# A change to a kernel

A Trainium2 kernel in raw Bass. Each change is traced through the code before it is run; then its result is given, and at the end why.

## The inputs

From the reference program:

~~~python
D_MODEL = 1024
BATCH = 1
SEQ = 512
DEPTH = 1
DEC_BATCH = 8
DEC_SEQ = 1
PAST_LEN = 4096
PAGE_SIZE = 128
DH = 64
HA = 8
KVA = 2
GA = HA // KVA
IDX_H = 4
IDX_D = 64
IDX_TOPK = 256
HB = 8
KVB = 2
GB = HB // KVB
CMP_LEN = 32
CMP_STRIDE = 16
CMP_HID = 64
SLC_LEN = 64
SLC_N = 16
WINDOW = 512
MEM_TOK = 256
HM = 4
DHM = 128
N_BUCKETS = 32
MAX_DIST = 128
N_KEYS = 128
N_EXPERTS = N_KEYS * N_KEYS
PEER_HEADS = 8
PEER_DK = 128
PEER_TOPK = 16
MIX_W = 512
N_BRANCH = 3
Q_BLOCK = 128
SLC_Q_BLOCK = 32
PEER_BLOCK = 128
EPS = 1e-6
IN_SPLITS = (('q_a', HA * DH), ('kv_a', KVA * 2 * DH), ('q_idx', IDX_H * IDX_D), ('w_idx', IDX_H), ('k_idx', IDX_D), ('q_b', HB * DH), ('kv_cmp', KVB * 2 * DH), ('kv_slc', KVB * 2 * DH), ('kv_win', KVB * 2 * DH), ('g_nsa', HB * 3), ('q_m', HM * DHM))
IN_W = sum(n for _, n in IN_SPLITS)
kernel_name = 'hybrid_dsa_nsa_mem_peer_step'
~~~

The reference program's inputs, by name, type and shape:

~~~text
x_prompt: float32 [1, 512, 1024]
x_sample: float32 [8, 1, 1024]
mem_prompt: float32 [1, 256, 1024]
cache_a_kv: float32 [320, 128, 2, 2, 64]
cache_a_kidx: float32 [320, 128, 64]
cache_cmp_kv: float32 [320, 128, 2, 2, 64]
cache_slc_kv: float32 [320, 128, 2, 2, 64]
cache_win_kv: float32 [8, 512, 2, 2, 64]
cache_mem_kv: float32 [8, 256, 4, 2, 128]
page_table: int32 [8, 32]
ln_mix: float32 [1024]
w_in: float32 [1024, 2908]
g_qa: float32 [64]
g_ka: float32 [64]
g_qb: float32 [64]
g_kcmp: float32 [64]
g_kslc: float32 [64]
g_kwin: float32 [64]
g_qm: float32 [128]
g_km: float32 [128]
rel_table: float32 [32, 16]
w_cmp1: float32 [2, 32, 64, 64]
w_cmp2: float32 [2, 64, 64]
cmp_pe: float32 [2, 32, 64]
ln_mem: float32 [1024]
w_mem_kv: float32 [1024, 1024]
w_gate: float32 [1024, 3072]
w_branch: float32 [3, 512, 1024]
w_out: float32 [1024, 1024]
ln_ffn: float32 [1024]
w_pq: float32 [1024, 1024]
sub_keys: float32 [2, 128, 64]
u_tab: float32 [16384, 1024]
v_tab: float32 [16384, 1024]
~~~

## The kernel

This version passes the check below. Parts that the changes do not touch are left out, as marked.

~~~python
import math
from contextlib import ExitStack, contextmanager
import numpy as np
import concourse.bass as bass
from concourse import mybir
F32 = mybir.dt.float32
U32 = mybir.dt.uint32
I32 = mybir.dt.int32
ALU = mybir.AluOpType
ACT = mybir.ActivationFunctionType
AX = mybir.AxisListType.X
P = 128
D = 1024
KD = D // P
NPOOL = 320
SEQ, DB, PAST, PAGE = 512, 8, 4096, 128
NPAGE = PAST // PAGE
TP = SEQ // P
NT = TP + 1
ROWS = [P] * TP + [DB]
NCOL = SEQ + DB
DH, HQ, KV, GRP = 64, 8, 2, 4
IH, TOPA_P, TOPA_S = 4, 128, 256
STRIDE, HID = 16, 64
NCH_S, NCH_P = PAST // STRIDE, SEQ // STRIDE
NCMP_S, NCMP_P = NCH_S - 1, NCH_P - 1
OCT = 8
BLK, NBLK, NSEL = 64, PAST // 64, 16
WIN, MEM, HM, DHM = 512, 256, 4, 128
NB = 32
HP, NKEY, PTOP = 8, 128, 16
EPS = 1e-6
# ... lines 33 to 35 left out
Q_B, KV_C, KV_S, KV_W, G_N, Q_M, IN_W = 1092, 1604, 1860, 2116, 2372, 2396, 2908
# ... lines 37 to 40 left out
    half = NB // 2
# ... lines 42 to 48 left out
        self.eng, self.sem, self.n = eng, sem, 0
# ... lines 50 to 55 left out
    def link(self, ins):
        self.need(self.put(ins))
FIRST_TILES = 2
RETRIEVE_HALF, RETRIEVE_NEXT, MERGE, TURN, LINEAR, NORM, RETRIEVE_LAST = 22, 40, 44, 4, 12, 9, 64
# ... lines 60 to 62 left out
CHUNK, LAG, AHEAD, SETTLE, RELOAD = 16, 24, 3, 4, 30
def adds_on_vector(n):
    step, m = n + LAG, n % (HP * PTOP)
# ... lines 66 to 82 left out
        take = {"tensor": block.tensor, "vector": block.vector, "scalar": block.scalar, "gpsimd": block.gpsimd, "sync": block.sync}[name]
        def program(f):
            @take
            def _(eng):
                for _ in f(eng) or ():
                    pass
# ... lines 89 to 100 left out
        self.ended, self.stages, self.before = ended, {name: [] for name in ENGINES}, 0
        self.now = {name: None for name in ENGINES}
        self.next_step = 0
        self.to_clear, self.live = [], []
    def stage(self, first, last, give_back, counted=True):
# ... lines 106 to 132 left out
        self.beside, self.first, self.last, self.taken = beside, first, last, 0
# ... lines 134 to 150 left out
        self.clears, self.beside.to_clear = self.beside.to_clear, []
# ... lines 152 to 162 left out
class Kernel:
    def __init__(self, nc, ins, outs, scratch):
        self.nc, self.i, self.o, self.s = nc, ins, outs, scratch
        self.beside = None
        self.ctx = ExitStack()
        self.live = []
    def sem(self, name):
        live = self.live if self.beside is None else self.beside.live
        live.append(self.nc.alloc_semaphore(name=name))
        return live[-1]
    def gather_sem(self, name):
        self.live.append(self.nc.alloc_semaphore(name=name))
# ... lines 175 to 178 left out
    def block(self, steps=1, apart=False):
# ... lines 180 to 189 left out
        steps = list(range(end)) + [10 ** 9]
        for lane in lanes:
# ... lines 192 to 194 left out
            def _(sp):
                for s in steps:
                    for lane in lanes:
                        lane.advance("sync", sp, s)
            @block.gpsimd
            def _(pool):
                for s in steps:
                    for lane in lanes:
                        lane.advance("gpsimd", pool, s)
            @block.tensor
            def _(pe):
                for s in steps:
                    for lane in lanes:
                        lane.advance("tensor", pe, s)
            @block.scalar
            def _(act):
                for s in steps:
                    for lane in lanes:
                        lane.advance("scalar", act, s)
            @block.vector
            def _(dve):
                for s in steps:
                    for lane in lanes:
                        lane.advance("vector", dve, s)
# ... lines 219 to 228 left out
    def sb(self, name, shape, dt=F32, ctx=None):
        return (ctx or self.ctx).enter_context(self.nc.sbuf_tensor(name, shape, dt))
    def ps(self, name, shape, ctx, dt=F32):
        return ctx.enter_context(self.nc.psum_tensor(name, shape, dt))
    def constants(self):
        nc, i = self.nc, self.i
        self.ident = self.sb("ident", [P, P])
        self.eps = self.sb("eps", [P, 1])
        self.g64 = self.sb("g64", [P, 6, DH])
        self.g128 = self.sb("g128", [P, 2, DHM])
        ident = self.ident
# ... lines 240 to 242 left out
            def _(pool):
                pool.memset(ident[:], 0.0).then_inc(zero_done, 1)
                pool.memset(self.eps[:], EPS)
                pool.wait_ge(zero_done, 1)
                pool.affine_select(out=ident[:], in_=ident[:], compare_op=ALU.not_equal, fill=1.0, base=0,
                                   pattern=[[-1, P]], channel_multiplier=1).then_inc(ident_done, 1)
    def gains(self):
        i, g64, g128 = self.i, self.g64, self.g128
# ... lines 251 to 253 left out
            def _(sp):
                for n, name in enumerate(("g_qa", "g_ka", "g_qb", "g_kcmp", "g_kslc", "g_kwin")):
                    sp.dma_start(g64[:, n, :], i[name].partition_broadcast(P)).then_inc(gains_in, 16)
                for n, name in enumerate(("g_qm", "g_km")):
                    sp.dma_start(g128[:, n, :], i[name].partition_broadcast(P)).then_inc(gains_in, 16)
            @block.vector
            def _(dve):
                yield 1.0
                dve.wait_ge(gains_in, 8 * 16)
                dve.tensor_scalar_mul(g64[:, 0, :], g64[:, 0, :], -DH ** -0.5).then_inc(scaled, 1)
                dve.tensor_scalar_mul(g64[:, 2, :], g64[:, 2, :], -DH ** -0.5).then_inc(scaled, 1)
    def norm_rows(self, tag, load, gain, rows, out_t, keep=None, space=None, steps=NORM):
        nc, ident = self.nc, self.ident
        nt = len(rows)
        ctx = ExitStack()
        with ctx:
# ... lines 270 to 280 left out
            g_in, sq_done, chain, xn_done, tr_done, out_done, junk_done = (
# ... lines 282 to 284 left out
            with self.block(steps) as block:
                @block.sync
                def _(sp):
                    if from_dram:
                        for t, r in enumerate(rows):
                            sp.dma_start(x[:r, t, :], load[t]).then_inc(x_in[t], 16)
                    sp.dma_start(gb[:], gain.partition_broadcast(P)).then_inc(g_in, 16)
# ... lines 292 to 326 left out
                def _(pe):
                    for t, r in enumerate(rows):
                        yield at(t, 0.6)
                        pe.wait_ge(xn_done, t + 1)
                        for half in range(2):
                            u = 2 * t + half
                            if u >= 2:
                                pe.wait_ge(out_done, u - 1)
                            for k in range(4):
# ... lines 336 to 341 stand in the diff
        chunks = [(c, min(step, width - c)) for c in range(0, width, step)]
        ctx = ExitStack()
        with ctx:
            w = loaded[0] if loaded else space if space is not None else self.sb(f"{tag}_w", [P, 2, KD, step], F32, ctx)
            w = w if isinstance(w, list) else [w[:, b] for b in range(2)]
            acc = self.ps(f"{tag}_acc", [P, 4, 512], ctx)
            w_in = [self.sem(f"{tag}_w_in{b}") for b in range(2)] if loaded is None else loaded[1]
            mm_done, even_out, odd_out, also_done = (self.sem(f"{tag}_{n}") for n in ("mm", "even_out", "odd_out", "also"))
            units = [(j, t) for j in range(len(chunks)) for t in range(nt)]
            U = len(units)
            with self.block(steps) as block:
                @block.sync
                def _(sp):
# ... lines 355 to 359 left out
                    for count, dst, src, sem in ahead:
                        sp.wait_ge(mm_done, count)
# ... lines 362 to 389 left out
                def _(act):
                    if add is None:
                        yield from evacuate(act, 0, lambda e, o, p, t, c0, n: e.copy(o, p), even_out)
# ... lines 393 to 403 left out
    def norm_heads(self, tag, x, rows, groups, space=None, steps=1, after=None):
        nc = self.nc
        heads = sum(g[1] for g in groups)
        ctx = ExitStack()
# ... lines 408 to 410 left out
            chain, sums_done, root_done = (self.sem(f"{tag}_{n}") for n in ("chain", "sums", "root"))
# ... lines 412 to 443 left out
                def _(act):
                    yield 0.45
                    act.wait_ge(sums_done, 1)
                    act.activation(ss[:], ss[:], ACT.Sqrt).then_inc(root_done, 1)
    def transposes(self, tag, batches, steps=TURN, waits=(), store=None):
        nc, ident = self.nc, self.ident
        ctx = ExitStack()
# ... lines 451 to 480 left out
                def _(act):
                    for u in range(0, len(batches), 2):
                        yield min(1.0, 0.8 * (u + 1.2) / n_batch)
                        act.wait_ge(tr_done, u + 1)
                        act.copy(batches[u][0], bank(u)).then_inc(act_out, 1)
                @block.vector
                def _(dve):
                    for u in range(1, len(batches), 2):
                        yield min(1.0, 0.8 * (u + 1.2) / n_batch)
                        dve.wait_ge(tr_done, u + 1)
                        dve.tensor_copy(batches[u][0], bank(u)).then_inc(dve_out, 1)
# ... lines 492 to 495 left out
            def _(sp):
                with self.nc.allow_non_contiguous_dma(reason="small rows"):
                    for dst, src in pairs:
                        sp.dma_start(dst, src).then_inc(done, 16)
                sp.wait_ge(done, 16 * len(pairs))
    def build(self):
        nc, i, o = self.nc, self.i, self.o
        with self.ctx:
# ... lines 504 to 506 left out
            xT = self.sb("xn_t", [P, KD, NCOL])
            self.xT = xT
            xs = self.xs = [i["x_prompt"][0, P * t:P * t + P, :] for t in range(TP)] + [i["x_sample"][:, 0, :]]
# ... lines 510 to 520 left out
    def attention(self, ctx):
# ... lines 522 to 524 left out
        self.ht = self.sb("heads_t", [P, N_SLOT, SEQ], F32, ctx)
# ... lines 526 to 529 left out
        self.vals = self.sb("values", [P, NT, 3, KV, DH], F32, ctx)
# ... lines 531 to 534 left out
        self.kcp_t = self.sb("cmp_kp_t", [P, KV, NCH_P], F32, ctx)
        self.vc = self.sb("cmp_v", [P, DB, 2, KV, DH], F32, ctx)
        self.vcp = self.sb("cmp_vp", [NCH_P, KV, DH], F32, ctx)
        self.cmp_peh = self.sb("cmp_peh", [P, 1], F32, ctx)
        self.sample_constants(ctx)
        mt = MEM // P
        late = self.o_rest.rearrange("p a b -> p (a b)")
        self.mkv = late[:, :mt * HM * 2 * DHM].rearrange("p (t w) -> p t w", t=mt)
# ... lines 543 to 547 left out
        tmp = ExitStack()
# ... lines 549 to 552 left out
        h, self.xf_prompt = (self.heads_space(TP * D * n, [TP, D]) for n in (1, 0))
        self.finish_prompt("fp", 0, FIRST_TILES, h[:, :FIRST_TILES], self.o_first)
        tmp.close()
        self.recycle()
        self.prompt_experts()
# ... lines 558 to 593 stand in the diff
                pairs.append((o[name + "_p"][0, P * t:P * t + P], pr[:, t, c0:c0 + w]))
            if name != "win_kv":
                pairs.append((o[name + "_s"][:, 0], pr[:DB, TP, c0:c0 + w]))
        pairs.append((o["win_kv_s"][:, WIN - 1], pr[:DB, TP, KV_W:KV_W + 256]))
        pairs.append((o["win_kv_s"][:, 0:WIN - 1], i["cache_win_kv"][:, 1:WIN]))
        self.turn_heads(self.keep_rows(pairs))
    def project_heads(self, pr):
        i, g64, g128 = self.i, self.g64, self.g128
# ... lines 602 to 610 left out
        words = self.vals[:].rearrange("p a b c d -> p (a b c d)")
        sq, first, sums = words[:, :512], 512, []
        for _, _, groups in chunks:
            nh = sum(g[1] for g in groups)
            sums.append(words[:, first:first + NT * nh].rearrange("p (t h) -> p t h", h=nh))
            first += NT * nh
# ... lines 617 to 625 stand in the diff
                c0, nh, stride, size, _ = group
                return pr[:ROWS[t], t, c0:c0 + nh * stride].rearrange("p (h s) -> p h s", s=stride)[:, :, :size]
# ... lines 628 to 635 stand in the diff
                        if j >= 2:
                            yield (j - 1) / nj
                            sp.wait_ge(mm_done, (j - 1) * NT)
                        sp.dma_start(w[:, j % 2, :, :n], i["w_in"][:, c0:c0 + n].rearrange("(k p) n -> p k n", p=P)).then_inc(w_in[j % 2], 16)
                @block.tensor
                def _(pe):
                    for u, (j, t) in enumerate(units):
                        n, r = chunks[j][1], ROWS[t]
# ... lines 644 to 653 stand in the diff
                def _(act):
                    def root(j):
                        act.wait_ge(sums_done, j + 1)
                        act.activation(sums[j], sums[j], ACT.Sqrt).then_inc(root_done, 1)
                    for u, (j, t) in enumerate(units):
                        yield min(1.0, (u + 1.2) / U)
                        if u % 2 == 0:
                            dst, src = place(u)
                            act.wait_ge(mm_done, u + 1)
                            act.copy(dst, src).then_inc(even_out, 1)
# ... lines 664 to 667 left out
                def _(dve):
                    c = Chain(dve, chain)
                    def add_squares(j, t):
                        u, r, h = NT * j + t, ROWS[t], 0
                        if u % 2 == 0:
                            dve.wait_ge(even_out, u // 2 + 1)
                        else:
                            dve.wait_ge(odd_out, u // 2 + 1)
                        for group in chunks[j][2]:
                            v, nh, size = view(t, group), group[1], group[3]
# ... lines 678 to 687 left out
                    def scale(j, t):
                        r, h = ROWS[t], 0
                        for group in chunks[j][2]:
                            v, nh, size, gain = view(t, group), group[1], group[3], group[4]
# ... lines 692 to 714 left out
    def keep_rows(self, pairs):
        pr, vals, w_idx, g_nsa = self.pr, self.vals, self.w_idx, self.g_nsa
        less, ident8, self.less_done = self.less, self.ident[:DB, :DB], self.sem("less_done")
        s, gates_out, gates_in = self.s, self.sem("gates_out"), self.sem("gates_in")
        kept, gated, own_chain, new_rows = self.sem("values_kept"), self.sem("gates_done"), self.sem("own_chain"), self.stores("new_rows")
        ctx = ExitStack()
        with ctx:
            prod = self.sb("own_prod", [DB, IH, DH], F32, ctx)
            dots = self.sb("own_dots", [DB, IH], F32, ctx)
            def store(sp):
                with self.nc.allow_non_contiguous_dma(reason="small rows"):
# ... lines 726 to 728 left out
                    sp.wait_ge(gated, NT)
                    sp.wait_ge(kept, 4 * NT)
# ... lines 731 to 735 left out
                    yield 1.0
                    sp.wait_ge(gates_in, 16)
                    sp.wait_ge(new_rows, 16 * len(pairs))
# ... lines 739 to 744 stand in the diff
                            pool.tensor_copy(vals[:r, t, n], src).then_inc(kept, 1)
                        pool.tensor_copy(w_idx[:r, t, :], pr[:r, t, W_I:W_I + IH]).then_inc(kept, 1)
                @block.scalar
                def _(act):
                    for t, r in enumerate(ROWS):
                        act.activation(g_nsa[:r, t, :], pr[:r, t, G_N:G_N + 3 * HQ], ACT.Sigmoid).then_inc(gated, 1)
                @block.vector
                def _(dve):
# ... lines 753 to 760 left out
                    dve.tensor_scalar(less[:], ident8, -1.0, None, ALU.mult).then_inc(self.less_done, 1)
        return store
    def memory_rows(self, ss):
        i, o, mkv = self.i, self.o, self.mkv
        mt = MEM // P
        words = self.ht[:].rearrange("p a b -> p (a b)")
        early = self.o_first.rearrange("p a b -> p (a b)")
        def space(first, shape):
            size = shape[0] * shape[1]
            return words[:, first:first + size].rearrange("p (a b) -> p a b", b=shape[1])
        mem_t, x, xn = space(0, [KD, MEM]), space(KD * MEM, [mt, D]), space(KD * MEM + mt * D, [mt, D])
# ... lines 772 to 783 stand in the diff
        i, s = self.i, self.s
        nt = PAST // P + 1
        width, NBANK = nt * P, 4
        words = self.ht[:].rearrange("p a b -> p (a b)")
        dist_i = self.o_all[:NB, :width].bitcast(I32)
        dist, hot = words[:NB, :width], words[:NB, width:2 * width]
        at = 2 * width
        flat = words[:, at:at + nt * 16]
        by_head = words[:16, at + nt * 16:at + nt * 16 + 1024].rearrange("p (a b) -> p a b", b=512)
        at = at + nt * 16 + 1024
# ... lines 794 to 798 left out
        ctx = ExitStack()
        with ctx:
            ps = self.ps("bias_ps", [P, NBANK, 512], ctx)
            loaded, iota_done, hot_done, rep_done, mm, out, chain, stored, *row_stored = (
                self.sem(f"bias_{n}") for n in ("loaded", "iota", "hot", "rep", "mm", "out", "chain", "stored", "row_even", "row_odd"))
# ... lines 804 to 809 stand in the diff
                    sp.wait_ge(out, 5)
                    sp.dma_start(s["bias_back"], back).then_inc(stored, 16)
                    sp.dma_start(s["bias_pos"][:nt * P].rearrange("(t p) h -> p t h", p=P), flat.rearrange("p (t h) -> p t h", h=16)).then_inc(stored, 16)
# ... lines 813 to 817 left out
                    sp.wait_ge(stored, 32)
                    for sem in row_stored:
# ... lines 820 to 825 stand in the diff
                    c = Chain(dve, chain)
                    yield 0.1
# ... lines 828 to 838 left out
                    dve.sem_inc(hot_done, 1)
# ... lines 840 to 843 left out
                    dve.sem_inc(out, 1)
# ... lines 845 to 892 left out
    def turn_heads(self, store):
        pr, ht, ident, less = self.pr, self.ht, self.ident, self.less
        batches = []
        for t, r in enumerate(ROWS):
            row = pr[:r, t, :]
            if t < TP:
                keys = [row[:, c0 + 128 * g:c0 + 128 * g + DH] for c0 in (KV_A, KV_S, KV_W) for g in range(KV)] + [row[:, K_I:K_I + DH]]
                srcs = [row[:, c:c + P] for c0 in (Q_A, Q_B, Q_M) for c in range(c0, c0 + 512, P)]
                srcs += [(k, ident) for k in keys]
                srcs += [row[:, Q_I:Q_I + P], row[:, Q_I + P:Q_I + 2 * P]]
            else:
                srcs = [row[:, Q_M + P * h:Q_M + P * h + P] for h in range(HM)]
            dst = ht[:, :, P * t:P * t + P] if t < TP else self.qm_t
# ... lines 906 to 918 stand in the diff
        i = self.i
        w1 = [x.rearrange("p (r n) -> p r n", n=P) for x in self.compressed_space()]
        w2, pe_t = self.cmp_w2, self.cmp_pe
        zeroed, weights_in = self.sem("cw_zeroed"), self.sem("cw_weights_in")
        self.cmp_weights_in = weights_in
        with self.block(2) as block:
            @block.gpsimd
            def _(pool):
                for n in range(2):
                    pool.memset(w1[n], 0.0).then_inc(zeroed, 1)
                pool.memset(w2[:], 0.0).then_inc(zeroed, 1)
            @block.sync
            def _(sp):
                with self.nc.allow_non_contiguous_dma(reason="positional rows"):
                    sp.wait_ge(zeroed, 3)
                    for c in range(2):
                        half = slice(DH * c, DH * c + DH)
                        for n in range(2):
                            sp.dma_start(w1[n][half, :, half], i["w_cmp1"][c, STRIDE * n:STRIDE * n + STRIDE].rearrange("r d h -> d r h")).then_inc(weights_in, 16)
                        sp.dma_start(pe_t[half, :], i["cmp_pe"][c].rearrange("r d -> d r")).then_inc(weights_in, 16)
                        sp.dma_start(w2[half, half], i["w_cmp2"][c]).then_inc(weights_in, 16)
    def positional_sum(self):
        w1 = [x.rearrange("p (r n) -> p r n", n=P) for x in self.compressed_space()]
        pe_t, peh = self.cmp_pe, self.cmp_peh
        peh_mm, peh_done = self.sem("cw_peh_mm"), self.sem("cw_peh")
        with self.nc.psum_tensor("cw_ps", [P, 512], F32) as pp, self.block(8) as block:
            @block.tensor
            def _(pe):
                pe.wait_ge(self.cmp_weights_in, 8 * 16)
                for k in range(2 * STRIDE):
                    if k % 4 == 0:
                        yield 0.9 * k / (2 * STRIDE)
                    last = pe.matmul(pp[:, 0:1], w1[k // STRIDE][:, k % STRIDE, :], pe_t[:, k:k + 1], start=(k == 0), stop=(k == 2 * STRIDE - 1))
                last.then_inc(peh_mm, 1)
            @block.vector
            def _(dve):
# ... lines 955 to 1023 stand in the diff
        kc_t, vc, peh = self.kc_t, self.vc, self.cmp_peh
        NBUF, HALF = 3, NCH_S // 2
        PAIRS = STRIDE // 2
        tmp = ExitStack()
        with tmp:
            w2 = self.sb("cs_w2", [P, P], F32, tmp)
# ... lines 1030 to 1032 left out
            hid = self.sb("cs_hid", [P, KV, NCH_S], F32, tmp)
            kn = self.sb("cs_kn", [P, 2, KV, DH], F32, tmp)
            sq = self.sb("cs_sq", [P, 2, KV, DH], F32, tmp)
            ss = self.sb("cs_ss", [P, 2 * KV], F32, tmp)
            pp = self.ps("cs_pp", [P, 2, 512], tmp)
            hp = self.ps("cs_hp", [P, 2, 512], tmp)
            op = self.ps("cs_op", [P, 2, KV, 2, DH], tmp)
            kt = self.ps("cs_kt", [P, 512], tmp)
            (weights_in, table_in, zeroed, chain, part_mm, part_act, part_dve, hid_mm, hid_done, out_mm, out_v, kn_done, root_done, sq_sum,
             kt_mm, kt_out) = (self.sem(f"cs_{n}") for n in (
# ... lines 1043 to 1051 left out
                def _(dve):
                    dve.memset(w2[:], 0.0).then_inc(zeroed, 1)
# ... lines 1054 to 1218 left out
        ctx = ExitStack()
# ... lines 1220 to 1224 left out
    def bias_of(self, head, first, count, step=1):
        last = SEQ - 1 - first
        return self.bias_t[:, head, last - step * (count - 1):last + 1:step][:, ::-1]
    def select_prompt(self):
        nc, ht, w_idx, mask = self.nc, self.ht, self.w_idx, self.mask_a
        ctx = ExitStack()
# ... lines 1231 to 1239 left out
                def _(sp):
                    for n in (2, 3, 0, 1):
                        sp.dma_start(self.bias_t[:, 4 * n:4 * n + 4, :], bass.AP(self.s["bias_back"].tensor, 1 + 640 * 4 * n, [[1, P], [640, 4], [1, SEQ]])).then_inc(bias_in, 16)
# ... lines 1243 to 1300 left out
        nc, ht, ident = self.nc, self.ht, self.ident
        ctx = ExitStack()
# ... lines 1303 to 1417 left out
                def _(sp):
                    sp.dma_start(self.first_w[:], self.i["w_gate"][:, :512].rearrange("(k p) n -> p k n", p=P)).then_inc(self.first_w_in, 16)
                @block.gpsimd
                def _(pool):
                    pool.wait_ge(o_done, n_mem // 2)
                    for t in range(FIRST_TILES, TP):
                        pool.tensor_copy(self.o_cols(t)[:, 8:8 + HM, :], late_m[:, t - FIRST_TILES]).then_inc(late_done, 1)
                    pool.wait_ge(late_done, TP - FIRST_TILES)
# ... lines 1426 to 1494 left out
        ctx = ExitStack()
# ... lines 1496 to 1515 left out
        words = self.ht[:].rearrange("p a b -> p (a b)")
# ... lines 1517 to 1522 left out
        loaded, made, chain = self.sem("sc_loaded"), self.sem("sc_made"), self.sem("sc_chain")
        with self.block(3) as block:
            @block.sync
            def _(sp):
                sp.dma_start(pages_i, bass.AP(i["page_table"].tensor, 0, [[0, P], [1, DB * NPAGE]])).then_inc(loaded, 16)
                with nc.allow_non_contiguous_dma(reason="the table of pages"):
                    for q in range(16):
                        src = bass.AP(i["page_table"].tensor, q, [[0, 8], [16, 2 * DB]])
                        sp.dma_start(page_of[8 * q:8 * q + 8, :], src).then_inc(loaded, 16)
# ... lines 1532 to 1534 left out
                def link(ins):
                    nonlocal n
                    n += 1
                    ins.then_inc(made, 1)
                    pool.wait_ge(made, n)
# ... lines 1540 to 1563 left out
    def attend_samples(self, tag, nk, q0, keys, values, waits=(), keys_t=None, bias_t=None, bias=None, own=None, own_bias=0, gate=None,
                       prob=None, add=False, out0=0,
                       steps=20, scoring=0.4):
        nc, ident, qs = self.nc, self.ident, self.qs_t
        BH = DB * HQ
# ... lines 1569 to 1572 left out
        ctx = ExitStack()
# ... lines 1574 to 1739 left out
    def sample_dsa(self):
        nc, i, s = self.nc, self.i, self.s
        ctx = ExitStack()
        with ctx:
# ... lines 1744 to 1753 left out
            chain, was_new, old_self, new_self = (self.sem(f"da_{n}") for n in ("chain", "was_new", "old_self", "new_self"))
# ... lines 1755 to 1758 left out
            with nc.psum_tensor("da_h_ps", [P, 512], F32) as h_ps, self.block() as block:
# ... lines 1760 to 1776 left out
                def _(pe):
                    pe.wait_ge(was_new, 1)
                    pe.matmul(h_ps[:DB * HQ, :2 * DB], ones[:], is_new[:], start=True, stop=True).then_inc(new_self, 1)
# ... lines 1780 to 1785 left out
                def _(dve):
                    dve.tensor_copy(self.own_mask[:], own_saved[:]).then_inc(restored, 1)
# ... lines 1788 to 1802 left out
        nc, i, s, ident = self.nc, self.i, self.s, self.ident
        ctx = ExitStack()
# ... lines 1805 to 1819 left out
                def _(sp):
                    sp.dma_start(w[:].rearrange("p b h -> p (b h)"), bass.AP(s["w8"].tensor, 0, [[0, P], [1, DB * IH]])).then_inc(w_in, 16)
                    sp.wait_ge(sum_done, NU)
                    sp.dma_start(s["score"].rearrange("b (h c t) -> c (b h) t", h=2, t=STRIDE), sc[:]).then_inc(stored, 16)
                    sp.wait_ge(stored, 16)
# ... lines 1825 to 1898 left out
        ctx = ExitStack()
# ... lines 1900 to 1960 left out
                def _(pool):
                    pool.iota(grid_i[:], pattern=[[1, P]], base=1024, channel_multiplier=-1).then_inc(iota_done, 1)
                    pool.iota(col_i[:], pattern=[[P, 2], [0, DB]], base=0, channel_multiplier=1).then_inc(iota_done, 1)
                    pool.iota(seg_i[:], pattern=[[0, 1]], base=0, channel_multiplier=1).then_inc(iota_done, 1)
# ... lines 1965 to 2075 left out
        ctx = ExitStack()
# ... lines 2077 to 2097 left out
                def _(dve):
                    dve.memset(bias[:, BLK * (NSLOT - 1):], NEG).then_inc(dropped, 1)
# ... lines 2100 to 2106 left out
        ctx = ExitStack()
# ... lines 2108 to 2130 left out
                def _(sp):
                    sp.dma_start(pages_i[:], bass.AP(self.i["page_table"].tensor, 0, [[NPAGE, DB], [0, KV], [1, NPAGE]])).then_inc(pages_in, 16)
# ... lines 2133 to 2191 left out
        ctx = ExitStack()
# ... lines 2193 to 2201 left out
        nc, i, ident = self.nc, self.i, self.ident
        ctx = ExitStack()
        mt, BH = MEM // P, DB * HM
# ... lines 2205 to 2252 left out
                def _(act):
                    yield after(2.5)
                    act.wait_ge(soft_in, 1)
                    act.activation(pr[:], pr[:], ACT.Exp, bias=mx[:], scale=DHM ** -0.5, accum_out=sm[:]).then_inc(exp_done, 1)
# ... lines 2257 to 2279 left out
    def finish_rows(self, tag, x_t, o_t, rows, load_x, h, xf, save=(), ahead=False, extra=(), early=False):
        nt, i = len(rows), self.i
        t_view = o_t[:, :KD]
        tmp = ExitStack()
# ... lines 2284 to 2322 left out
        words = self.ht[:].rearrange("p a b -> p (a b)")
        return words[:, first:first + shape[0] * shape[1]].rearrange("p (a b) -> p a b", b=shape[1])
    def prompt_experts(self):
        ctx = ExitStack()
# ... lines 2327 to 2382 left out
    def merge(self, tag, xT, oT, rows, mixed, also, depth=2, ahead=(), weights=None, after=()):
        nc, i = self.nc, self.i
        nt = len(rows)
        ctx = ExitStack()
# ... lines 2387 to 2468 left out
    def retrieval(self, tag, q_t, rows, ctx, keys, idx_done, t0=0, halves=False):
        nc, i, ident = self.nc, self.i, self.ident
# ... lines 2471 to 2484 left out
        ss = self.sb(f"{tag}_pk_sum", [P, HP], F32, ctx)
        s_ps = self.ps(f"{tag}_pk_s_ps", [P, 4, 4, NKEY], ctx)
        mm, out_done, taken, tile_done, chain, diff_done, exp_done = (self.sem(f"{tag}_{n}") for n in (
            "mm", "out", "taken", "tile", "chain", "diff", "exp"))
# ... lines 2489 to 2593 left out
            def _(sp):
                sp.dma_start(part["keys_t"][:], i["sub_keys"]).then_inc(keys_in, 16)
            @block.tensor
            def _(pe):
                pe.wait_ge(keys_in, 16)
                part["scores"](pe, 0)
            @block.scalar
            def _(act):
                part["keep"](act, 0)
                part["soft"](act, 0, heads)
            @block.vector
            def _(dve):
                for _ in part["pick"](dve, 0, heads):
                    pass
                part["gate"](dve, 0, heads)
# ... lines 2609 to 2612 left out
            def _(act):
                yield 1.0
                part["soft"](act, 0, heads)
            @block.vector
            def _(dve):
                for m, _ in enumerate(part["pick"](dve, 0, heads)):
                    yield min(m / STEPS, 1.0)
                part["gate"](dve, 0, heads)
# ... lines 2621 to 2624 left out
            def _(pe):
                for n in range(n_rest):
                    yield n / n_rest
                    part["scores"](pe, tile + n)
            @block.scalar
            def _(act):
                for n in range(n_rest):
                    yield n / n_rest
                    part["keep"](act, tile + n)
                    yield (n + 1) / n_rest
                    part["soft"](act, tile + n)
            @block.vector
            def _(dve):
                for n in range(n_rest):
                    for m, _ in enumerate(part["pick"](dve, tile + n)):
                        yield min(n + m / STEPS, n + 1) / n_rest
                    yield (n + 1) / n_rest
                    part["gate"](dve, tile + n)
    def mix_prompt(self, idx, gate, dots, coef, u, v, x, y, diag, y_ps, chosen, beside, merged):
        nc, i, ident, o = self.nc, self.i, self.ident, self.o
# ... lines 2645 to 2771 left out
            def _(sp):
                beside.advance("sync", sp, 10 ** 9)
    def expert_samples(self, y, xf, keys_t, iota_f):
        nc, i, ident = self.nc, self.i, self.ident
        N, HALF, AT = PTOP // 2, P // 2, P + DB
        ctx = ExitStack()
# ... lines 2778 to 2954 left out
    for name, shape in _OUTS:
        outs[name] = nc.dram_tensor(f"out_{name}", shape, _mybir.dt.float32, kind="ExternalOutput").ap()
    for name, shape in _SCRATCH:
# ... lines 2958 to 2961 left out
    for name, shape in _OUTS:
# ... lines 2963 to 2966 left out
~~~

## The check

Each version is built for the chip and then run in the instruction-level simulator with its race detector on. The run must end, and the outputs must be finite and agree with the reference within bounds. A version can fail by a data race, a semaphore race, a deadlock, NaN or inf, wrong values, a read of memory that it has not written, or a refusal by the build. The simulator fills memory that was never written with NaN and refuses most reads of bytes that still belong to an earlier tile.

## Change 1, to the kernel above

~~~diff
--- before.py
+++ after.py
@@ -336,6 +336,7 @@
                                 c0 = (4 * half + k) * P
                                 last = pe.transpose(tr[:, half, k, :r], xn[:r, t, c0:c0 + P], ident[:r, :r])
                             last.then_inc(tr_done, 1)
+        return out_done
     def linear(self, tag, xt, rows, weights, width, out, add=None, also=(), loaded=None, space=None, step=512, steps=LINEAR, ahead=()):
         nc = self.nc
         nt = len(rows)
@@ -558,36 +559,53 @@
         self.recycle()
     def prepare(self, ctx):
         i = self.i
-        tables, rows = self.lanes = Beside(self.sem("tables_ended")), Beside(self.sem("rows_ended"))
+        lane = {name: Beside(self.sem(f"{name}_ended")) for name in ("tables", "rows", "first")}
+        tables, rows, first = self.lanes = lane["tables"], lane["rows"], lane["first"]
         self.cmp_w2 = self.sb("cmp_w2", [P, P], F32, ctx)
         self.cmp_pe = self.sb("cmp_pe_t", [P, 2 * STRIDE], F32, ctx)
-        mem_ss = self.sb("mem_ss", [P, 8], F32, ctx)
         self.less = self.sb("less_ident", [DB, DB], F32, ctx)
+        small = self.sb("norm_sums", [P, 8 + NT], F32, ctx)
+        words, late = (x.rearrange("p a b -> p (a b)") for x in (self.ht[:], self.o_rest))
+        def rows_of(first):
+            return words[:, first:first + NT * D].rearrange("p (a b) -> p a b", b=D)
+        banks = ExitStack()
+        with banks:
+            banks.enter_context(self.nc.psum_tensor("bank_pad", [P, 4, 512], F32))
+            self.beside = first
+            with ExitStack():
+                self.mixed_in = self.norm_rows("mix", self.xs, i["ln_mix"], ROWS, self.xT, steps=12,
+                                               space=(rows_of(0), rows_of(NT * D), late[:, :D], late[:, D:2 * D], small[:, 8:]))
+            turned = self.ps("ct_ps", [P, 512], banks)
+            hidden = self.ps("cp_ps", [P, 512], banks)
+            self.beside = rows
+            rows.next_step = 5
+            self.project(ctx, first)
         self.beside = tables
+        tables.next_step = 1
         self.gains()
         self.gains_ready = tables.before
         self.load_compress_weights()
+        tables.next_step = 13
         self.bias_tables()
         self.positional_sum()
         self.weights_ready = tables.before
-        self.memory_rows(mem_ss)
+        self.memory_rows(small[:, :8])
         self.fill_constants()
         self.heads_free = tables.before
+        self.beside = first
+        first.next_step = 45
+        self.compress_prompt(turned, hidden)
+        self.compressed = first.before
         self.beside = rows
-        with self.nc.psum_tensor("lane_banks", [P, 4, 512], F32):
-            tmp = ExitStack()
-            with tmp:
-                self.norm_rows("mix", self.xs, i["ln_mix"], ROWS, self.xT, steps=12)
-            tmp = ExitStack()
-            with tmp:
-                self.project(tmp)
-            self.compress_prompt()
+        with self.nc.psum_tensor("bank_pad_2", [P, 4, 512], F32):
+            self.store_and_turn()
         self.beside = None
-        self.run_lanes((tables, rows))
-    def project(self, ctx):
-        nc, i, o = self.nc, self.i, self.o
+        self.run_lanes((first, tables, rows))
+    def project(self, ctx, first):
         pr = self.pr = self.sb("proj", [P, NT, IN_W], F32, ctx)
         self.project_heads(pr)
+    def store_and_turn(self):
+        i, o, pr = self.i, self.o, self.pr
         pairs = []
         for name, c0, w in (("a_kv", KV_A, 256), ("a_kidx", K_I, 64), ("cmp_kv", KV_C, 256), ("slc_kv", KV_S, 256), ("win_kv", KV_W, 256)):
             for t in range(TP):
@@ -617,9 +635,10 @@
         ctx = ExitStack()
         with ctx:
             w = self.sb("in_w", [P, 2, KD, 512], F32, ctx)
-            acc = self.ps("in_acc", [P, 4, 512], ctx)
+            acc = self.ps("in_acc", [P, 2, 512], ctx)
             w_in = [self.sem(f"in_w_in{b}") for b in range(2)]
             mm_done, even_out, odd_out, chain, sums_done, root_done = (self.sem(f"in_{n}") for n in ("mm", "even_out", "odd_out", "chain", "sums", "root"))
+            self.first_group = (even_out, 3), (odd_out, 2)
             units = [(j, t) for j in range(nj) for t in range(NT)]
             U = len(units)
             def view(t, group):
@@ -628,8 +647,8 @@
             def place(u):
                 c0, n, _ = chunks[units[u][0]]
                 t = units[u][1]
-                return pr[:ROWS[t], t, c0:c0 + n], acc[:ROWS[t], u % 4, :n]
-            with self.block(60) as block:
+                return pr[:ROWS[t], t, c0:c0 + n], acc[:ROWS[t], u % 2, :n]
+            with self.block(62) as block:
                 @block.sync
                 def _(sp):
                     for j, (c0, n, _) in enumerate(chunks):
@@ -644,10 +663,12 @@
                         yield u / U
                         if t == 0:
                             pe.wait_ge(w_in[j % 2], 16 * (j // 2 + 1))
-                        if u >= 4:
-                            pe.wait_ge((even_out, odd_out)[u % 2], (u - 4) // 2 + 1)
+                        if j == 0:
+                            pe.wait_ge(self.mixed_in, 2 * t + 2)
+                        if u >= 2:
+                            pe.wait_ge((even_out, odd_out)[u % 2], (u - 2) // 2 + 1)
                         for k in range(KD):
-                            last = pe.matmul(acc[:r, u % 4, :n], self.xT[:, k, P * t:P * t + r], w[:, j % 2, k, :n],
+                            last = pe.matmul(acc[:r, u % 2, :n], self.xT[:, k, P * t:P * t + r], w[:, j % 2, k, :n],
                                              start=(k == 0), stop=(k == KD - 1))
                         last.then_inc(mm_done, 1)
                 @block.scalar
@@ -739,6 +760,7 @@
             with self.block(4, apart=True) as block:
                 @block.gpsimd
                 def _(pool):
+                    pool.wait_ge(self.lanes[2].ended, self.compressed)
                     for t, r in enumerate(ROWS):
                         for n, c0 in enumerate((KV_A, KV_S, KV_W)):
                             src = pr[:r, t, c0:c0 + 256].rearrange("p (g s) -> p g s", g=KV)[:, :, DH:]
@@ -772,12 +794,12 @@
         first = KD * MEM + 2 * mt * D
         w = words[:, first:first + 2 * KD * 256].rearrange("p (b k n) -> p b k n", b=2, n=256)
         self.norm_rows("mem", [i["mem_prompt"][0, P * t:P * t + P, :] for t in range(mt)], i["ln_mem"], [P] * mt, mem_t,
-                       space=(x, xn, early[:, :D], early[:, D:2 * D], ss[:, :mt]), steps=8)
-        self.linear("mem_kv", mem_t, [P] * mt, i["w_mem_kv"], HM * 2 * DHM, mkv, space=w, step=256, steps=16)
+                       space=(x, xn, early[:, :D], early[:, D:2 * D], ss[:, :mt]), steps=6)
+        self.linear("mem_kv", mem_t, [P] * mt, i["w_mem_kv"], HM * 2 * DHM, mkv, space=w, step=256, steps=12)
         self.norm_heads("mem_heads", mkv, [P] * mt, [(0, HM, 2 * DHM, DHM, self.g128[:, 1, :])],
-                        space=(early[:, :512], early[:, D:D + mt * HM].rearrange("p (t h) -> p t h", h=HM)), steps=6)
+                        space=(early[:, :512], early[:, D:D + mt * HM].rearrange("p (t h) -> p t h", h=HM)), steps=4)
         self.transposes("mem_k", [(self.km_t[:, 0:4, P * t:P * t + P],
-                                   [mkv[:, t, 2 * DHM * h:2 * DHM * h + DHM] for h in range(HM)]) for t in range(mt)])
+                                   [mkv[:, t, 2 * DHM * h:2 * DHM * h + DHM] for h in range(HM)]) for t in range(mt)], steps=2)
         self.copies("mem_rows", [(o["mem_kv_p"][0, P * t:P * t + P, :], mkv[:, t, :]) for t in range(mt)],
                     self.stores("mem_rows"))
     def bias_tables(self):
@@ -804,6 +826,7 @@
             with self.block(16) as block:
                 @block.sync
                 def _(sp):
+                    sp.wait_ge(self.mixed_in, 2 * NT)
                     sp.dma_start(bounds, i["bounds"]).then_inc(loaded, 16)
                     sp.dma_start(table, i["rel_table"]).then_inc(loaded, 16)
                     yield 0.5
@@ -820,6 +843,7 @@
                         sp.wait_ge(sem, 8 * NROW)
                 @block.gpsimd
                 def _(pool):
+                    pool.wait_ge(self.mixed_in, 2 * NT)
                     pool.iota(dist_i, pattern=[[-1, width]], base=PAST, channel_multiplier=0).then_inc(iota_done, 1)
                 @block.vector
                 def _(dve):
@@ -906,13 +930,11 @@
             for n in range(0, len(srcs), 4):
                 m = min(4, len(srcs) - n)
                 batches.append((dst[:, n:n + m, :], srcs[n:n + m]))
-            if t < TP:
-                batches.append((self.cmp_rows_t()[:, :, P * t:P * t + P], [row[:, KV_C + 2 * DH * g:KV_C + 2 * DH * (g + 1)] for g in range(KV)]))
         row = pr[:DB, TP, :]
         batches.append((self.qs_t[:], [(row[:, c0 + DH * h:c0 + DH * (h + 1)], less) for c0 in (Q_A, Q_B) for h in range(HQ)]))
         batches.append((self.qi_t[:], [(row[:, Q_I + DH * h:Q_I + DH * (h + 1)], ident) for h in range(IH)]))
         batches.append((self.ks_t[:], [row[:, c0 + 128 * g:c0 + 128 * g + DH] for c0 in (KV_A, KV_S, KV_W) for g in range(KV)]))
-        self.transposes("turn", batches, steps=12, waits=[(self.lanes[0].ended, self.heads_free), (self.less_done, 1)], store=store)
+        self.transposes("turn", batches, steps=12, waits=[(self.lanes[0].ended, self.heads_free), (self.lanes[2].ended, self.compressed), (self.less_done, 1)], store=store)
     def cmp_rows_t(self):
         return self.o_first.rearrange("p a b -> p (a b)")[:, 2 * D:].rearrange("p (g n) -> p g n", g=KV)
     def load_compress_weights(self):
@@ -955,69 +977,94 @@
                 yield 1.0
                 dve.wait_ge(peh_mm, 1)
                 dve.tensor_copy(peh[:], pp[:, 0:1]).then_inc(peh_done, 1)
-    def compress_prompt(self):
-        ident = self.ident
+    def compress_prompt(self, turned, ps):
+        ident, pr = self.ident, self.pr
         kcp_t, vcp, peh, w2 = self.kcp_t, self.vcp, self.cmp_peh, self.cmp_w2
         w1 = [x.rearrange("p (r n) -> p r n", n=P) for x in self.compressed_space()]
         ct, n = self.cmp_rows_t(), NCMP_P
-        ctx = ExitStack()
-        with ctx:
-            hid = self.sb("cp_hid", [P, KV, NCH_P], F32, ctx)
-            kn = self.sb("cp_kn", [NCH_P, KV, DH], F32, ctx)
-            sq = self.sb("cp_sq", [NCH_P, KV, DH], F32, ctx)
-            ss = self.sb("cp_ss", [NCH_P, KV], F32, ctx)
-            kdup = self.sb("cp_kdup", [NCH_P, KV, 2, DH], F32, ctx)
-            hp = self.ps("cp_hp", [P, 512], ctx)
-            op = self.ps("cp_op", [P, KV, 2, DH], ctx)
-            kt = self.ps("cp_kt", [P, 512], ctx)
-            chain, hid_mm, hid_done, out_mm, kn_done, root_done, sq_sum, kt_mm = (self.sem(f"cp_{x}") for x in (
-                "chain", "hid_mm", "hid", "out_mm", "kn", "root", "sq_sum", "kt_mm"))
-            tables = self.lanes[0]
-            with self.block(8) as block:
-                @block.tensor
-                def _(pe):
-                    pe.wait_ge(tables.ended, self.weights_ready)
-                    for j in range(2):
-                        for r in range(STRIDE):
-                            k = STRIDE * j + r
-                            last = pe.matmul(hp[:, :KV * n].rearrange("p (g n) -> p g n", g=KV), w1[j][:, r, :],
-                                             ct[:, :, k:k + STRIDE * (n - 1) + 1:STRIDE], start=(k == 0), stop=(k == 2 * STRIDE - 1))
-                    last.then_inc(hid_mm, 1)
-                    pe.wait_ge(hid_done, 1)
-                    for g in range(KV):
-                        last = pe.matmul(op[:n, g].rearrange("p c d -> p (c d)"), hid[:, g, :n], w2[:], start=True, stop=True)
-                    last.then_inc(out_mm, 1)
-                    pe.wait_ge(kn_done, 1)
-                    for g in range(KV):
-                        last = pe.transpose(kt[:, NCH_P * g:NCH_P * g + n], kdup[:n, g].rearrange("p t d -> p (t d)"), ident[:n, :n])
-                    last.then_inc(kt_mm, 1)
-                @block.scalar
-                def _(act):
-                    act.wait_ge(hid_mm, 1)
-                    act.activation(hid[:, :, :n], hp[:, :KV * n].rearrange("p (g n) -> p g n", g=KV), ACT.Gelu_apprx_tanh,
-                                   bias=peh[:, 0:1]).then_inc(hid_done, 1)
-                    act.wait_ge(sq_sum, 1)
-                    act.activation(ss[:n], ss[:n], ACT.Sqrt).then_inc(root_done, 1)
-                @block.vector
-                def _(dve):
-                    c_ = Chain(dve, chain)
-                    dve.wait_ge(out_mm, 1)
-                    c_.link(dve.tensor_copy(vcp[:n], op[:n, :, 1, :]))
-                    c_.link(dve.tensor_copy(kn[:n], op[:n, :, 0, :]))
-                    c_.link(dve.tensor_tensor(sq[:n], kn[:n], kn[:n], ALU.mult))
-                    c_.link(dve.tensor_reduce(ss[:n], sq[:n], AX, ALU.add))
-                    c_.link(dve.tensor_scalar(ss[:n], ss[:n], 1.0 / DH, EPS, ALU.mult, ALU.add))
-                    dve.sem_inc(sq_sum, 1)
-                    dve.wait_ge(root_done, 1)
-                    c_.link(dve.reciprocal(ss[:n], ss[:n]))
-                    for g in range(KV):
-                        c_.link(dve.scalar_tensor_tensor(out=kn[:n, g, :], in0=kn[:n, g, :], scalar=ss[:n, g:g + 1], in1=self.g64[:n, 3, :],
-                                                         op0=ALU.mult, op1=ALU.mult))
-                    for half in range(2):
-                        last = dve.tensor_copy(kdup[:n, :, half, :], kn[:n])
-                    last.then_inc(kn_done, 1)
-                    dve.wait_ge(kt_mm, 1)
-                    c_.link(dve.tensor_copy(kcp_t[:, :, :n], kt[:, :KV * NCH_P].rearrange("p (g n) -> p g n", g=KV)[:, :, :n]))
+        words = self.vals[:].rearrange("p a b c d -> p (a b c d)")
+        at = 672
+        def take(rows, *shape):
+            nonlocal at
+            size = math.prod(shape)
+            at += size
+            x = words[:rows, at - size:at]
+            names = "abc"[:len(shape)]
+            return x if len(shape) == 1 else x.rearrange(f"p ({' '.join(names)}) -> p {' '.join(names)}", **dict(zip(names[1:], shape[1:])))
+        hid, kn, sq, ss, kdup = take(P, KV, NCH_P), take(NCH_P, KV, DH), take(NCH_P, KV, DH), take(NCH_P, KV), take(NCH_P, KV, 2, DH)
+        hp = ps[:, :KV * n].rearrange("p (g n) -> p g n", g=KV)
+        op = ps[:, 64:64 + KV * 2 * DH].rearrange("p (g c d) -> p g c d", g=KV, c=2)
+        kt = ps[:, 384:384 + KV * NCH_P].rearrange("p (g n) -> p g n", g=KV)
+        chain, ct_mm, ct_done, hid_mm, hid_done, out_mm, kn_done, root_done, sq_sum, kt_mm = (self.sem(f"cp_{x}") for x in (
+            "chain", "ct_mm", "ct", "hid_mm", "hid", "out_mm", "kn", "root", "sq_sum", "kt_mm"))
+        tables = self.lanes[0]
+        with self.block(20) as block:
+            @block.tensor
+            def _(pe):
+                pe.wait_ge(tables.ended, self.weights_ready)
+                for sem, count in self.first_group:
+                    pe.wait_ge(sem, count)
+                for g in range(KV):
+                    yield 0.2 * g
+                    if g:
+                        pe.wait_ge(ct_done, g)
+                    for t in range(TP):
+                        last = pe.transpose(turned[:, P * t:P * t + P], pr[:, t, KV_C + 2 * DH * g:KV_C + 2 * DH * (g + 1)], ident[:])
+                    last.then_inc(ct_mm, 1)
+                yield 0.4
+                pe.wait_ge(ct_done, KV)
+                for j in range(2):
+                    for r in range(STRIDE):
+                        k = STRIDE * j + r
+                        if r == 8:
+                            yield 0.4 + 0.1 * j
+                        last = pe.matmul(hp, w1[j][:, r, :], ct[:, :, k:k + STRIDE * (n - 1) + 1:STRIDE], start=(k == 0), stop=(k == 2 * STRIDE - 1))
+                last.then_inc(hid_mm, 1)
+                yield 0.65
+                pe.wait_ge(hid_done, 1)
+                for g in range(KV):
+                    last = pe.matmul(op[:n, g].rearrange("p c d -> p (c d)"), hid[:, g, :n], w2[:], start=True, stop=True)
+                last.then_inc(out_mm, 1)
+                yield 0.95
+                pe.wait_ge(kn_done, 1)
+                for g in range(KV):
+                    last = pe.transpose(kt[:, g, :n], kdup[:n, g].rearrange("p t d -> p (t d)"), ident[:n, :n])
+                last.then_inc(kt_mm, 1)
+            @block.scalar
+            def _(act):
+                yield 0.58
+                act.wait_ge(hid_mm, 1)
+                act.activation(hid[:, :, :n], hp, ACT.Gelu_apprx_tanh, bias=peh[:, 0:1]).then_inc(hid_done, 1)
+                yield 0.8
+                act.wait_ge(sq_sum, 1)
+                act.activation(ss[:n], ss[:n], ACT.Sqrt).then_inc(root_done, 1)
+            @block.vector
+            def _(dve):
+                c_ = Chain(dve, chain)
+                for g in range(KV):
+                    yield 0.1 + 0.2 * g
+                    dve.wait_ge(ct_mm, g + 1)
+                    dve.tensor_copy(ct[:, g, :], turned[:]).then_inc(ct_done, 1)
+                yield 0.75
+                dve.wait_ge(out_mm, 1)
+                c_.link(dve.tensor_copy(vcp[:n], op[:n, :, 1, :]))
+                c_.link(dve.tensor_copy(kn[:n], op[:n, :, 0, :]))
+                c_.link(dve.tensor_tensor(sq[:n], kn[:n], kn[:n], ALU.mult))
+                c_.link(dve.tensor_reduce(ss[:n], sq[:n], AX, ALU.add))
+                c_.link(dve.tensor_scalar(ss[:n], ss[:n], 1.0 / DH, EPS, ALU.mult, ALU.add))
+                dve.sem_inc(sq_sum, 1)
+                yield 0.87
+                dve.wait_ge(root_done, 1)
+                c_.link(dve.reciprocal(ss[:n], ss[:n]))
+                for g in range(KV):
+                    c_.link(dve.scalar_tensor_tensor(out=kn[:n, g, :], in0=kn[:n, g, :], scalar=ss[:n, g:g + 1], in1=self.g64[:n, 3, :],
+                                                     op0=ALU.mult, op1=ALU.mult))
+                for half in range(2):
+                    last = dve.tensor_copy(kdup[:n, :, half, :], kn[:n])
+                last.then_inc(kn_done, 1)
+                yield 1.0
+                dve.wait_ge(kt_mm, 1)
+                c_.link(dve.tensor_copy(kcp_t[:, :, :n], kt[:, :, :n]))
     def compress_samples(self, wts):
         nc, i, ident = self.nc, self.i, self.ident
         tag = "cs"
~~~

### Trace

1. Hunks in order.
- `norm_rows` returns `out_done`.
- `prepare` makes a third lane `first`. The mix norm's buffers move into `ht` and `o_rest`, with `norm_sums` [P, 13]. PSUM gets `bank_pad`, `ct_ps`, `cp_ps` and `bank_pad_2`. Start steps are set by hand and `proj` goes on `ctx`.
- `store_and_turn` is split off `project`.
- `in_acc` shrinks from 4 banks to 2, `first_group` is new, and the block becomes 62 steps.
- The projection's PE waits on `mixed_in` and indexes `u % 2`.
- `keep_rows` gpsimd waits on lane 2.
- The memory stages shorten.
- `bias_tables` sync and gpsimd wait on `mixed_in`.
- `turn` drops the `cmp_rows_t` batch and gains a wait.
- `compress_prompt` is rewritten: own transposes, scratch in `vals`, PSUM passed in.

2. Mix space. `rows_of(0)` and `rows_of(NT * D)` cover words 0 to 10240 of `ht`. A prompt tile in `turn_heads` has 12 + 7 + 2 = 21 slots, and 21·512 = 10752, so they fit. `late[:, :D]` and `late[:, D:2 * D]` are 2048 words, and `small[:, 8:]` is 5 columns for 5 tiles. The order x, xn, two D-wide rows, sums matches the memory norm's tuple.

3. Does the tables lane overwrite those words early? `load_compress_weights` clears `compressed_space()`, whose definition is left out. In the old order the prompt compression read those weights beside `memory_rows`, which uses `ht` words 0 to 6144 + 4096 = 10240 and `late[:, :2048]`. The norm takes exactly that extent, so it adds no overlap there. `bias_tables` writes `dist_i` only after `pool.wait_ge(self.mixed_in, 2 * NT)`, and its loads follow the same wait on sync. That is the last transpose evacuation, after every read of x and xn. Its vector lines are partly left out. `memory_rows` follows in the same lane.

4. Is `mixed_in` the right count? The norm's units are `u = 2 * t + half`, and its own PE waits `out_done, u - 1`. Tile 0 is out at 2, tile 2 at 6, tile 4 at 10. The projection waits `2 * t + 2` = 2, 6, 10, and the bias waits 10. Units of `j >= 1` follow on the same PE after count 10. Closed.

5. PSUM. `bank_pad` holds banks 0–3. The norm's `tr`, indexed half, k, P, takes 2 banks (4–5) and is freed while tracing. `ct_ps` and `cp_ps` then take 4 and 5, and `in_acc` takes 6 and 7. The tables lane, traced after `banks` closes, gets 0–3; bias uses `NBANK` = 4 and `linear` uses [P, 4, 512]. `turn` sits in 4–7 behind `bank_pad_2`. Its PE waits for `lanes[2].ended` at `compressed`, so banks 4–5 are free. Banks 6–7 belong to its own lane.

6. Two-bank `acc`. u = 0 and 1 have no wait; u = 2 waits `even_out` ≥ 1 and u = 3 waits `odd_out` ≥ 1. u = 17 waits `odd_out` ≥ (15)//2 + 1 = 8, that is units 1..15. Each wait names exactly the previous user of that bank. PE and evacuator are therefore never in one bank together, the collision the Trainium skill's PSUM page says the hardware does not arbitrate.

7. Queue order at the start. The norm fills steps 0–12 and the projection begins at 5. With 6 chunks, U = 30, and units 0..4 come at about 5, 7.1, 9.1, 11.2, 13.3. If the norm's `at(t, 0.6)` spreads five tiles over its 12 steps, its transposes are queued at 1.4, 3.8, 6.2, 8.6, 11.0, each ahead of its matmul. With 7 chunks unit 4 comes at 12.1, still later. Bias waits come at 13. The exact `at` is left out.

8. Compression input. PE waits `weights_ready` and then `(even_out, 3), (odd_out, 2)`: units 0,2,4 and 1,3, all of chunk 0. Is `KV_C` in chunk 0? The chunk list is left out, so this cannot be settled. If it came late, then at step 45 the projection is only at fraction 40/62, and PE could transpose unwritten `pr` columns. The name `first_group` and the counts fit a list that starts with that group; no printed line contradicts it.

9. Compression data path.
- g = 0: four transposes fill `turned`, `ct_mm` 1, copy, `ct_done` 1. g = 1 waits that, then `ct_done` reaches 2.
- The matmul reads ct up to k = 31 + 16·30 = 511, inside 512.
- ct is o_first words 2048..3071. `dist_i` reaches there, but `weights_ready` follows `bias_tables`; memory uses only `early[:, :2D]`.
- In the `cp_ps` bank, `hp` takes columns 0–61, `op` 64–319, `kt` 384–447. Each `start` comes after the former group is complete and read: `hid_done` before `op`, `kn_done` before `kt`. The vector reads of `op` are chained before `kn_done`. No partial sum is lost to a cleared bank.

10. Scratch in `vals`. It starts at 672 and takes 64 + 128 + 128 + 2 + 256 = 578, ending at 1250 of 5·3·2·64 = 1920. The projection's squares take 512 words, and 8+2+8+2+2+4 = 26 heads by 5 tiles give 130, ending at 642 (the groups themselves are left out). The later writer of `vals` waits `self.lanes[2].ended, self.compressed`. `take` shapes agree with use, `ss` staying two-dimensional. `peh` and `g64` are written before `weights_ready`, which the PE and its followers inherit.

11. Could late names be read too soon? `project` is traced before `gains_ready` exists, but lane bodies are generators advanced by `run_lanes`, after `prepare` has set it. `heads_free` is evaluated as an argument in `turn_heads`, now called after assignment. Closed, barring an eager read in the unseen lines.

12. Deadlock. Compression steps: PE 45, DVE 47, PE 49, DVE 51, PE 53–55, ACT 56.6, PE 58, DVE 60, ACT 61, DVE 62.4, PE 64, DVE 65. Every wait follows its producer. Tables run 13+16+8+6+12+4+2, ending at 61, then copies and `fill_constants`. `rows` reaches its next stage at 67, so the `heads_free` wait comes after unless `fill_constants` is longer than a few steps.

13. Could a clear hit a cross-lane wait on `mixed_in` or `even_out`? The clearing code is left out. `cmp_weights_in` is allocated two stages before `positional_sum` waits on it, so a stage change alone does not clear earlier semaphores.

14. `proj` on `ctx` is 5·2908·4 = 58160 bytes, beside the same 32 KiB `in_w`; the old norm buffers and compression tiles no longer add. No total can be formed, but the peak here does not visibly grow.

15. Weighing: no printed line gives a certain fault. The riskiest new access is the PE transpose of `pr[:, t, KV_C...]`, closed by the `first_group` waits if chunk 0 holds those columns. Next is lane step order near 62–67. The forecast is a pass.

Verdict before the run: it passes the check (chance of passing: 72 in 100).

### Result

The version passed the check. It also gave the right result on a Trainium2 chip.

## Why change 1 passed

A near version failed with a data race:

~~~text
PsumBankConflict: PSUM bank conflict (core 0): DVE READ(turn_tr) and the earlier PE WRITE(cp_ps) both use PSUM bank 5, partitions 0-31, and nothing orders them: the earlier instruction is PE instruction #543 and engine DVE is only synchronized with PE instructions through #537.
Prior Instruction I-940 :  PE Matmult out=[dt.float32@cp_ps_set+416:[[512, 128], [1, 31]]] in=[dt.float32@ident_set:[[128, 31], [1, 31]], dt.float32@values_set+1122:[[1920, 31], [1, 128]]] start_tensor_calc=True stop_tensor_calc=True is_transpose=True tile_size=(32, 128) tile_position=(0, 0)  update:S[cp_kt_mm]++1
[cut]
~~~

From that version to this one:

~~~diff
--- before.py
+++ after.py
@@ -594,5 +594,5 @@
         self.heads_free = tables.before
         self.beside = first
-        first.next_step = 48
+        first.next_step = 45
         self.compress_prompt(turned, hidden)
         self.compressed = first.before
@@ -649,5 +649,5 @@
                 t = units[u][1]
                 return pr[:ROWS[t], t, c0:c0 + n], acc[:ROWS[t], u % 2, :n]
-            with self.block(60) as block:
+            with self.block(62) as block:
                 @block.sync
                 def _(sp):
@@ -935,5 +935,5 @@
         batches.append((self.qi_t[:], [(row[:, Q_I + DH * h:Q_I + DH * (h + 1)], ident) for h in range(IH)]))
         batches.append((self.ks_t[:], [row[:, c0 + 128 * g:c0 + 128 * g + DH] for c0 in (KV_A, KV_S, KV_W) for g in range(KV)]))
-        self.transposes("turn", batches, steps=12, waits=[(self.lanes[0].ended, self.heads_free), (self.less_done, 1)], store=store)
+        self.transposes("turn", batches, steps=12, waits=[(self.lanes[0].ended, self.heads_free), (self.lanes[2].ended, self.compressed), (self.less_done, 1)], store=store)
     def cmp_rows_t(self):
         return self.o_first.rearrange("p a b -> p (a b)")[:, 2 * D:].rearrange("p (g n) -> p g n", g=KV)
~~~

The easiest place to break is PSUM bank 5. `prepare` allocates `turned` and `hidden` (`cp_ps`) and releases them when `banks` closes, although the compression uses them later. `bank_pad_2` then leaves `turn` the upper four banks, so `turn_tr` shares bank 5 with `cp_ps`. The two blocks belong to different lanes, and `heads_free` covers only the tables lane.

The line that states this order outright is the `turn` call's new `(self.lanes[2].ended, self.compressed)`. The near version lacked it, and its message names the result. DVE READ(turn_tr) met PE WRITE(cp_ps) at `cp_ps_set+416`, which is 384 + 32, the transpose for g = 1. DVE was synchronized with PE only through #537, and the write is #543. So the first `turn` transposes likely stood on PE before the compression's last ones.

The step changes fit that wait. Before, the compression ran from 48 to 68 and the projection ended at 65. Now they end at 65 and 67, and the last PE transposes fall at 64. With the wait alone, PE would likely have stalled ahead of them (not run). With the steps alone, PE's queue would likely have ordered the reported pair (not run either), so the passing run does not separate the two edits.

The deciding rule, that two engines must not touch one bank and quadrant unordered, stands in the message and on the Trainium skill's PSUM page.

The trace in hindsight. Step 5 decided it. It put `ct_ps` and `cp_ps` in banks 4 and 5, `turn` in 4–7, and named the `compressed` wait; the near run confirms bank 5. One reason in step 3 is false: in the old order the compression stood behind `turn`, which waited for `heads_free`, so it read the weights after `memory_rows` and not beside it. The weights had to outlive `memory_rows`, so the step's conclusion stands. Recounts agree: 1250 in `vals` (the message's `values_set+1122` is 994 + 128), 8 in step 6, PE at 64 and rows at 67 in step 12. Step 15 ranked the `pr` transpose riskiest, while the near run points at the bank. The pass settles steps 8, 12 and 13 as far as the check goes. Step 5's "Its PE waits" rests on left-out lines of `transposes`. Step 7 guessed `at`, step 8 the chunk list, step 9 the `o_all` layout, and steps 10 and 11 also lean on left-out lines.

To carry over. When PSUM is released during tracing but used later by another lane, check that the next tenant of the bank waits for that lane's end. Then check that the wait is queued on PE after the old tenant's last instruction.
